# A change to a kernel

A Trainium2 kernel in Tile. Each change is traced through the code before it is run; then its result is given, and at the end why.

## The inputs

From the reference program:

~~~python
D_MODEL = 1024
BATCH = 1
SEQ = 1024
DEPTH = 1
CHUNK = 64
LEFT_CHUNKS = 8
BAND = (LEFT_CHUNKS + 1) * CHUNK
Q_BLOCK = 128
MLA_HEADS = 8
MLA_Q_RANK = 256
MLA_KV_RANK = 128
MLA_NOPE = 64
MLA_ROPE = 32
MLA_QK = MLA_NOPE + MLA_ROPE
MLA_V = 64
ROPE_THETA = 10000.0
CA_HEADS = 8
CA_HEAD_DIM = 64
REL_CLIP = 128
D_MIX = MLA_HEADS * MLA_V + CA_HEADS * CA_HEAD_DIM
D_IN = MLA_Q_RANK + MLA_KV_RANK + MLA_ROPE + 3 * CA_HEADS * CA_HEAD_DIM
D_FF = 2816
CONV_WIDTH = 3
N_MOD = 6
EPS = 1e-6
NEG_INF = -1e30
kernel_name = "hybrid_mla_chunkband_convffn_adaln"
_drawn_inputs = setup_inputs
def setup_inputs(seed: int = 0) -> dict:
    key = jax.random.key(seed)
    ks = jax.random.split(key, 24)
    f32 = jnp.float32
    def nrm(k, shape, fan_in):
        return jax.random.normal(k, shape, f32) * (fan_in ** -0.5)
    def gain(k, shape):
        return 1.0 + 0.05 * jax.random.normal(k, shape, f32)
    L = DEPTH
    x = jax.random.normal(ks[0], (BATCH, SEQ, D_MODEL), f32)
    c = jax.random.normal(ks[1], (BATCH, D_MODEL), f32)
    offsets = jax.random.randint(ks[2], (BATCH, 1), 0, 4096, dtype=jnp.int32)
    positions = (offsets + jnp.arange(SEQ, dtype=jnp.int32)[None, :]).astype(jnp.int32)
    return {
        "x": x,
        "c": c,
        "positions": positions,
        "w_ada": nrm(ks[3], (L, D_MODEL, N_MOD * D_MODEL), D_MODEL),
        "b_ada": 0.02 * jax.random.normal(ks[4], (L, N_MOD * D_MODEL), f32),
        "g_attn_norm": gain(ks[5], (L, D_MODEL)),
        "w_in": nrm(ks[6], (L, D_MODEL, D_IN), D_MODEL),
        "g_q_latent": gain(ks[7], (L, MLA_Q_RANK)),
        "g_kv_latent": gain(ks[8], (L, MLA_KV_RANK)),
        "w_q_up": nrm(ks[9], (L, MLA_Q_RANK, MLA_HEADS * MLA_QK), MLA_Q_RANK),
        "w_kv_up": nrm(ks[10], (L, MLA_KV_RANK, MLA_HEADS * (MLA_NOPE + MLA_V)), MLA_KV_RANK),
        "g_mla_q": gain(ks[11], (L, MLA_QK)),
        "g_mla_k": gain(ks[12], (L, MLA_QK)),
        "g_ca_q": gain(ks[13], (L, CA_HEAD_DIM)),
        "g_ca_k": gain(ks[14], (L, CA_HEAD_DIM)),
        "rel_bias": 0.5 * jax.random.normal(ks[15], (L, CA_HEADS, 2 * REL_CLIP + 1), f32),
        "w_out": nrm(ks[16], (L, D_MIX, D_MODEL), D_MIX),
        "g_mlp_norm": gain(ks[17], (L, D_MODEL)),
        "w_up": nrm(ks[18], (L, D_MODEL, 2 * D_FF), D_MODEL),
        "conv_w": nrm(ks[19], (L, CONV_WIDTH, 2 * D_FF), CONV_WIDTH),
        "conv_b": 0.02 * jax.random.normal(ks[20], (L, 2 * D_FF), f32),
        "w_down": nrm(ks[21], (L, D_FF, D_MODEL), D_FF),
    }
def setup_inputs(seed=0):
    import zlib
    import numpy as np
    out = dict(_drawn_inputs(seed))
    spreads = {}
    factors = {'g_attn_norm': 8.0,
     'g_q_latent': 8.0,
     'g_kv_latent': 5.771,
     'g_mla_q': 8.0,
     'g_mla_k': 8.0,
     'g_ca_q': 8.0,
     'g_ca_k': 8.0,
     'conv_b': 18.254,
     'g_mlp_norm': 6.295}
    for name, (base, spread) in spreads.items():
        noise = np.random.default_rng([zlib.crc32(name.encode()), seed]).standard_normal(out[name].shape)
        drawn = base * np.exp(spread * noise) if base else spread * noise
        out[name] = __import__('jax').numpy.asarray(drawn.astype(out[name].dtype))
    for name, factor in factors.items():
        out[name] = (out[name] * factor).astype(out[name].dtype)
    return out
~~~

## The kernel

This version passes the check below. Parts that the changes do not touch are left out, as marked.

~~~python
import math
from contextlib import ExitStack
import numpy as np
import concourse.bacc as bacc
import concourse.bass as bass
import concourse.tile as tile
from concourse import mybir
from concourse.bass_utils import run_bass_kernel_spmd
from concourse.masks import make_identity
F32 = mybir.dt.float32
F32R = mybir.dt.float32r
F16 = mybir.dt.float16
# ... lines 13 to 18 left out
MUL, ADD, SUB, MIN, MAX = ALU.mult, ALU.add, ALU.subtract, ALU.min, ALU.max
P = 128
D = 1024
S = 1024
NT = S // P
ND = D // P
# ... lines 25 to 28 left out
QR, KVR, ROPE, NOPE, VD = 256, 128, 32, 64, 64
QK = NOPE + ROPE
HD = 64
NM = QR + KVR + ROPE
GRP = 2
GSTEP, LAG = 2, 4
# ... lines 35 to 41 stand in the diff
C_INV, C_RQ, C_RK = 79, 95, 127
C_RB = 159
C_CV = 167
NC_PACK = C_CV + 44 * 4
TWO_PI = 2.0 * math.pi
MAGIC = 12582912.0
def _grid(x, q):
    return round(x / q) * q
def layer_kernel(ctx, tc, I, out):
    nc = tc.nc
# ... lines 52 to 59 stand in the diff
        elif eng == "p":
            pool.tensor_scalar(o, i, 1.0, 0.0, op0=MUL, op1=ADD)
        else:
            dve.tensor_copy(o, i)
    def lo_of(eng, o, i, hi):
        (pool if eng == "p" else dve).tensor_tensor(o, i, f32(hi), op=SUB)
    cst = ctx.enter_context(tc.tile_pool(name="cst", bufs=1))
    dram = ctx.enter_context(tc.tile_pool(name="dram", bufs=1, space=bass.MemoryType.DRAM))
    oT_d = dram.tile([ND, P, S], F32, name="oT_d")
    part_d = dram.tile([NT, P, D], F32, name="part_d")
    ga_d = dram.tile([P, D], F32, name="ga_d")
    x1_d = dram.tile([NT, P, D], F32, name="x1_d")
    g_d = dram.tile([NF, P, S], F32, name="g_d")
# ... lines 73 to 78 stand in the diff
    pool.memset(ones[:], 1.0)
    nhalf = cst.tile([P, 1], F32, name="nhalf")
    pool.memset(nhalf[:], -0.5)
    modT = cst.tile([P, 4, ND], F32, name="modT")
    cs = cst.tile([P, ND], F32, name="cs")
    act.activation(cs[:], pk[:, C_C:C_C + ND], AF.Silu)
    gk_ca = cst.tile([P, 1], F32, name="gk_ca")
    dve.scalar_tensor_tensor(gk_ca[:], pk[:, C_CAQ:C_CAQ + 1], -(HD ** -0.5),
                             pk[:, C_CAK:C_CAK + 1], op0=MUL, op1=MUL)
    gk_m = cst.tile([P, 1], F32, name="gk_m")
    dve.scalar_tensor_tensor(gk_m[:QK], pk[:QK, C_MQ:C_MQ + 1], -(QK ** -0.5),
                             pk[:QK, C_MK:C_MK + 1], op0=MUL, op1=MUL)
    dve.memset(gk_m[NOPE:QK], -(QK ** -0.5))
    def rsqrt_mean(r, ss, n, cols=None):
        sc = ss if cols is None else ss[:, cols]
        pool.tensor_scalar(sc, sc, 1.0 / n, EPS, op0=MUL, op1=ADD)
        pool.tensor_tensor(r, ss, nhalf[:].to_broadcast(list(r.shape)), op=ALU.pow)
    right = tc.tile_pool(name="hw", bufs=1, side="right")
    hw = right.__enter__()
    att_pg = tc.tile_pool(name="apg", bufs=1, side="left")
    apg = att_pg.__enter__()
# ... lines 100 to 103 left out
    psA = tc.tile_pool(name="psA", bufs=1, space=PSUM)
    ps = psA.__enter__()
    startp = tc.tile_pool(name="start", bufs=1, side="left")
    st = startp.__enter__()
    def rtile(name, shape=(P, 512), dt=F32):
        return apg.tile(list(shape), dt, name=name, tag="R", bufs=4)
    def qtile(name):
        return apg.tile([P, 512], F32, name=name, tag="sq", bufs=2)
    def atile(name):
        return apg.tile([P, 256], F32, name=name, tag="A", bufs=3)
    def pgtile(shape, dt, name):
        return apg.tile(shape, dt, name=name, tag="pg", bufs=6)
    def gemm3(pt, pairs, start=True, stop=True):
        n = len(pairs)
        for i, (sh, sl, mh, ml) in enumerate(pairs):
            pe.matmul(pt, sh, mh, start=(start and i == 0), stop=False)
            pe.matmul(pt, sh, ml, start=False, stop=False)
            pe.matmul(pt, sl, mh, start=False, stop=(stop and i == n - 1))
    trail = []
    def gemm3_f(pt, pairs, step=GSTEP):
# ... lines 124 to 132 left out
    def load_w(name, src, ncol, he="a", ssw=None):
        tiles = []
        for k in range(ND):
            if ncol <= 256:
                w = hw.tile([P, 2, 256], F32R, name=f"{name}s{k}", tag="ws", bufs=16)
                hi, lo = w[:, 0, :ncol], w[:, 1, :ncol]
            else:
                wh = hw.tile([P, 512], F32R, name=f"{name}h{k}", tag="ws", bufs=16)
                wl = hw.tile([P, 512], F32R, name=f"{name}l{k}", tag="ws", bufs=16)
                hi, lo = wh[:, :ncol], wl[:, :ncol]
            for c0 in range(0, ncol, 256):
                c = slice(c0, min(c0 + 256, ncol))
                raw = hw.tile([P, 256], F32, name=f"{name}r{k}_{c0}", tag="wr", bufs=3)
                rw = raw[:, :c.stop - c0]
                sp.dma_start(rw, src[:, k, c])
                if ssw is not None:
                    junk = qtile(f"{name}j{k}")
                    act.activation(junk[:, :c.stop - c0], rw, AF.Square, accum_out=ssw[:, k:k + 1])
                hi_of(he, hi[:, c], rw)
                lo_of("p", lo[:, c], rw, hi[:, c])
            tiles.append((hi, lo))
        return tiles
    xs = []
    ssx = cst.tile([P, NT], F32, name="ssx")
    rx = cst.tile([P, NT], F32, name="rx")
    for t in range(NT):
        xt = pgtile([P, D], F32, f"x{t}") if t < 4 else st.tile([P, D], F32, name=f"x{t}", tag="x", bufs=4)
        sp.dma_start(xt[:], I["x"][t * P:(t + 1) * P, :])
# ... lines 161 to 169 stand in the diff
        junk = st.tile([P, D], mybir.dt.bfloat16, name=f"xj{t}", tag="hv", bufs=2)
# ... lines 171 to 223 stand in the diff
            dve.tensor_scalar(o, o, MAGIC, None, op0=SUB)
            return o
        def fma(n, c, b):
            o = T()
            dve.scalar_tensor_tensor(o, n, c, b, op0=MUL, op1=ADD)
# ... lines 229 to 232 left out
        def reduce(src):
            n = rnd(src, 1.0 / TWO_PI)
            r = fma(n, -p1, src)
            r = fma(n, -p2, r)
            return fma(n, -p3, r)
        pf = cst.tile([P, NT], F32, name="pf")
        dve.tensor_copy(pf[:], pos_i[:])
        ang = T()
        dve.tensor_tensor(ang, pf[:].unsqueeze(2).to_broadcast([P, NT, 16]),
                          pk[:, C_INV:C_INV + 16].unsqueeze(1).to_broadcast([P, NT, 16]), op=MUL)
        nh = rnd(ang, 2.0 ** -20)
        rem = fma(nh, -(2.0 ** 20), ang)
        nm = rnd(rem, 2.0 ** -8)
        lo = fma(nm, -(2.0 ** 8), rem)
        tot = reduce(lo)
        for n, w in ((nh, 2.0 ** 20), (nm, 2.0 ** 8)):
            c = w - round(w / TWO_PI) * TWO_PI
            c1 = _grid(c, 2.0 ** -9)
            x = T()
            dve.tensor_scalar(x, n, c1, None, op0=MUL)
            x = fma(n, c - c1, reduce(x))
            y = T()
# ... lines 255 to 258 left out
        sn, cn, cl, c2, cl2 = T(), T(), T(), T(), T()
        dve.tensor_scalar(cl, tot, pi_s, -pi_s, op0=MIN, op1=MAX)
        act.activation(sn, cl, AF.Sin)
        dve.tensor_scalar(c2, tot, math.pi / 2, None, op0=ADD)
        dve.tensor_scalar(cl2, reduce(c2), pi_s, -pi_s, op0=MIN, op1=MAX)
        act.activation(cn, cl2, AF.Sin)
        for tab, c0 in ((tabq, C_RQ), (tabk, C_RK)):
            for half, trig in ((0, cn), (1, sn)):
                for j in range(2):
                    o = half * 32 + j * 16
                    dve.tensor_tensor(tab[:, :, o:o + 16], trig,
# ... lines 270 to 275 stand in the diff
    vscale = {}
    def pow2_scale(nm, ssw, b2, n, fac):
        t = cst.tile([P, 3, ND], F32, name=f"vs{nm}")
        dve.tensor_tensor(t[:, 0, :n], ssw, b2, op=MUL)
        pt = ps.tile([P, 512], F32, name=f"vsp{nm}", tag="mm", bufs=2)
        pe.matmul(pt[:, :n], ones[:], t[:, 0, :n], start=True, stop=True)
        dve.tensor_reduce(t[:, 1, 0:1], pt[:, :n], axis=AX.X, op=ADD)
        dve.tensor_scalar(t[:, 1, 0:1], t[:, 1, 0:1], fac, 1e-30, op0=MUL, op1=ADD)
        pool.tensor_tensor(t[:, 1, 1:2], t[:, 1, 0:1], nhalf[:], op=ALU.pow)
        ab = cst.tile([P, 2], F32, name=f"vab{nm}")
        dve.tensor_scalar(t[:, 2, 0:1].bitcast(I32), t[:, 1, 1:2].bitcast(I32), 0x7F800000, None, op0=ALU.bitwise_and)
        dve.reciprocal(t[:, 2, 1:2], t[:, 2, 0:1])
        dve.tensor_scalar(t[:, 2, 1:2], t[:, 2, 1:2], 1.0001, None, op0=MUL)
        dve.tensor_scalar(t[:, 2, 1:2].bitcast(I32), t[:, 2, 1:2].bitcast(I32), 0x7F800000, None, op0=ALU.bitwise_and)
        dve.tensor_scalar(ab[:, 0:1], t[:, 2, 0:1], VSCALE, None, op0=MUL)
        dve.tensor_scalar(ab[:, 1:2], t[:, 2, 1:2], 1.0 / VSCALE, None, op0=MUL)
        return ab[:, 0:1], ab[:, 1:2]
    hb = cst.tile([P, ND], F32, name="hb")
    dve.tensor_tensor(hb[:], modT[:, 1, :], modT[:, 1, :], op=MUL)
    hb2 = cst.tile([P, ND], F32, name="hb2")
    dve.tensor_tensor(hb2[:], modT[:, 0, :], modT[:, 0, :], op=MUL)
    dve.scalar_tensor_tensor(hb[:], hb[:], 1.0 / D, hb2[:], op0=MUL, op1=ADD)
    gb2 = cst.tile([P, 1], F32, name="gb2")
    dve.tensor_tensor(gb2[:], pk[:, C_GKL:C_GKL + 1], pk[:, C_GKL:C_GKL + 1], op=MUL)
    def qk_norm(src_psum, nm, qn, j0):
        raw = rtile(f"raw{nm}")
        act.activation(raw[:], src_psum, AF.Copy)
        sq = qtile(f"sq{nm}")
        act.activation(sq[:], raw[:], AF.Square)
        ss = cst.tile([P, 8], F32, name=f"ss{nm}", tag="ss", bufs=4)
        r = cst.tile([P, 8], F32, name=f"r{nm}", tag="rr", bufs=4)
        dve.tensor_reduce(ss[:], sq[:].rearrange("p (a b) -> p a b", a=8), axis=AX.X, op=ADD)
        rsqrt_mean(r[:], ss[:], HD)
        pool.tensor_tensor(qn[:, j0:j0 + 2, :].rearrange("p t (a b) -> p (t a) b", a=4),
                           raw[:].rearrange("p (a b) -> p a b", a=8),
                           r[:].unsqueeze(2).to_broadcast([P, 8, HD]), op=MUL)
    def proj2(pt, t0, w, ncol):
        for i in range(2):
            h, j = divmod(t0 + i, 4)
            sl = slice(j * P, (j + 1) * P)
# ... lines 316 to 321 stand in the diff
            qns[p, h] = pgtile([P, 4, 256], F32, f"qn{p}_{h}")
        for t in range(0, NT, 2):
            pt = ps.tile([P, 512], F32, name=f"ipq{p}_{t}", tag="mm", bufs=2)
            yield from proj2(pt, t, w, 256)
            qk_norm(pt[:], f"{p}_{t}", qns[p, t // 4], t % 4)
# ... lines 327 to 346 stand in the diff
            qk_norm(qk0[h][:, j * 256:(j + 2) * 256], f"0_{4 * h + j}", qns[0, h], j)
    def f_ada():
        for m in (2, 3, 4):
            for n in range(4):
                acc = atile(f"aacc{m}_{n}")
                c0 = m * D + n * 256
                for k in range(ND):
                    w = atile(f"aw{m}_{n}_{k}")
                    sp.dma_start(w[:], I["w_ada"][k * P:(k + 1) * P, c0:c0 + 256])
                    if k == 0:
                        dve.tensor_scalar(acc[:], w[:], cs[:, 0:1], None, op0=MUL)
                    else:
                        dve.scalar_tensor_tensor(acc[:], w[:], cs[:, k:k + 1], acc[:], op0=MUL, op1=ADD)
                    if k % 2 and k < ND - 1:
# ... lines 361 to 363 left out
                pt = ps.tile([P, 512], F32, name=f"p_ada{m}_{n}", tag="mm", bufs=2)
                if m == 2:
                    gate_bcast(pt[:, :256], acc, c0, 256, atile)
# ... lines 367 to 384 left out
    def rope_apply(o, x, tab, t, nh, tmp, eng=pool):
# ... lines 386 to 393 left out
    def f_m():
        w = load_w("wm_", I["w_m"], NM)
        lat = {}
        for t in range(NT):
            h, j = divmod(t, 4)
            sl = slice(j * P, (j + 1) * P)
            pt = ps.tile([P, 512], F32, name=f"mp_{t}", tag="mm", bufs=2)
# ... lines 401 to 417 left out
            if j == 3:
                for b in range(3):
                    ptt = ps.tile([P, 512], F32, name=f"lt_ps{h}_{b}", tag="T", bufs=TB)
                    for jj in range(4):
                        pe.transpose(ptt[:, jj * P:(jj + 1) * P], lat[4 * h + jj][:, b * P:(b + 1) * P], ident[:])
                    pg = pgtile([P, 2, 512], F32R, f"latT{h}_{b}")
# ... lines 424 to 428 left out
    G = {}
    def g4(shape, dt, name):
        return G["4"].tile(shape, dt, name=name, tag="G4", bufs=8)
    def g3(shape, dt, name):
        return G["3"].tile(shape, dt, name=name, tag="G3", bufs=16)
    mq, mk, mv = {}, {}, {}
    def vtile(name):
        return apg.tile([P, 512], F32, name=name, tag="v16", bufs=6)
# ... lines 437 to 441 left out
    def f_up(gr):
        if gr == 0:
            right.__exit__(None, None, None)
            for i in "4v3":
                G["cm" + i] = tc.tile_pool(name="gp" + i, bufs=1, side="right", reuse_waits="tile")
# ... lines 447 to 449 left out
        for k in range(2):
            w = g4([P, 2, 512], F32R, f"wq{gr}_{k}")
            hi_of("a", w[:, 0, :384], raws[k][:, :384])
            lo_of("p", w[:, 1, :384], raws[k][:, :384], w[:, 0, :384])
            wq.append(w)
        raw = raws[2]
        ssw = cst.tile([P, 1], F32, name=f"sswm{gr}")
        junk = qtile(f"wkj{gr}")
        act.activation(junk[:, 0:256].rearrange("p (a b) -> p a b", a=4),
                       raw[:].rearrange("p (a b) -> p a b", a=4)[:, :, NOPE:], AF.Square, accum_out=ssw[:])
        vscale["m", gr] = pow2_scale(f"m{gr}", ssw[:], gb2[:], 1, float(KVR))
        sc = vscale["m", gr][0]
        wk = g4([P, 2, 512], F32R, f"wk{gr}")
        hi_of("a", wk[:, 0], raw[:])
        lo_of("p", wk[:, 1], raw[:], wk[:, 0])
        for t in range(NT):
            h, j = divmod(t, 4)
            sl = slice(j * P, (j + 1) * P)
            if t == 3 and gr == 0:
                fetch_up(1)
            if t == 5 and gr == 1:
                fetch_wo(4, 0)
# ... lines 472 to 478 stand in the diff
            rq = rtile(f"uqr{gr}_{t}")
            act.activation(rq[:, :384], pt[:, :384], AF.Copy)
            sq = qtile(f"usq{gr}_{t}")
            act.activation(sq[:, :384], rq[:, :384], AF.Square)
            ss = cst.tile([P, 8], F32, name=f"uss{gr}_{t}", tag="ss", bufs=4)
            r = cst.tile([P, 8], F32, name=f"ur{gr}_{t}", tag="rr", bufs=4)
            dve.tensor_reduce(ss[:, 0:4], sq[:, :384].rearrange("p (a b) -> p a b", a=4), axis=AX.X, op=ADD)
            pt = ps.tile([P, 512], F32, name=f"ku{gr}_{t}", tag="mm", bufs=2)
            yield from gemm3_f(pt[:], [(latT[2, h][:, 0, sl], latT[2, h][:, 1, sl], wk[:, 0], wk[:, 1])])
            p4 = pt[:].rearrange("p (a b) -> p a b", a=4)
            raw = rtile(f"kraw{gr}_{t}")
            r3 = raw[:, :256].rearrange("p (a b) -> p a b", a=4)
            act.activation(r3, p4[:, :, 0:NOPE], AF.Copy)
            s3 = raw[:, 256:512].rearrange("p (a b) -> p a b", a=4)
            act.activation(s3, r3, AF.Square)
            dve.tensor_reduce(ss[:, 4:8], s3, axis=AX.X, op=ADD)
# ... lines 495 to 502 stand in the diff
            rope_apply(q_t[:, :, NOPE:], q_t[:, :, NOPE:], tabq, t, 4, rq[:, 0:256])
            k_t = mk[gr, t // 2][:, t % 2]
            dve.tensor_tensor(k_t[:, :, 0:NOPE], r3, r[:, 4:8].unsqueeze(2).to_broadcast([P, 4, NOPE]), op=MUL)
            dve.tensor_tensor(k_t[:, :, NOPE:], kr[:, t:t + 1, :].to_broadcast([P, 4, ROPE]),
                              r[:, 4:8].unsqueeze(2).to_broadcast([P, 4, ROPE]), op=MUL)
    def fetch_wo(k0, n):
        r = wo_raw[k0, n] = [vtile(f"wor{k}_{n}") for k in range(k0, k0 + 4)]
        for i in range(4):
            sp.dma_start(r[i][:], I["w_out"][(k0 + i) * P:(k0 + i + 1) * P, n * 512:(n + 1) * 512])
    def split_wo(k0, n, he, le):
        ws = []
        for i, raw in enumerate(wo_raw.pop((k0, n))):
            w = g4([P, 2, 512], F32R, f"wo{k0 + i}_{n}")
            hi_of(he, w[:, 0], raw[:])
            lo_of(le, w[:, 1], raw[:], w[:, 0])
            ws.append(w)
        return ws
    def f_oca():
# ... lines 521 to 527 left out
        for s in range(2 * NT):
# ... lines 529 to 535 left out
            pt = ps.tile([P, 512], F32, name=f"oc{t}_{n}", tag="mm", bufs=2)
            yield from gemm3_f(pt[:], [(hi[:, k], lo[:, k], ws[n][k][:, 0], ws[n][k][:, 1]) for k in range(4)])
            o = qtile(f"co{t}_{n}")
            act.activation(o[:], pt[:], AF.Copy)
            sp.dma_start(part_d[t][:, n * 512:(n + 1) * 512], o[:])
            if t == 5:
                ws.append(split_wo(4 * (1 - n), 1 - n, "a", "p"))
            lo = nxt
        fetch_wo(0, 1)
        wo.append(ws[2])
    wo, wo_raw, up_raw = [], {}, {}
    def qk_page(src, name, rows, tag, bufs, gain):
        pt = ps.tile([P, 512], F32, name=f"{name}_ps", tag="T", bufs=TB)
        for j in range(4):
            pe.transpose(pt[:rows, j * P:(j + 1) * P], src(j), ident[:])
        pg = at.tile([P, 2, 512], F32R, name=name, tag=tag, bufs=bufs)
        if gain is None:
            act.activation(pg[:rows, 0], pt[:rows], AF.Copy)
            dve.tensor_tensor(pg[:rows, 1], pt[:rows], f32(pg[:rows, 0]), op=SUB)
        else:
# ... lines 556 to 564 stand in the diff
            qpg, kpgs = u.pages()
            bias = u.bias() if u.band else None
# ... lines 567 to 574 stand in the diff
                n1 = n - n0
                c0 = 512 - n0 if n1 else 0
                segs = [(c0, lo * P, n0, 0)] if n0 else []
# ... lines 578 to 588 stand in the diff
                m = cst.tile([P, 1], F32, name=f"m{nm}", tag="m", bufs=4)
                if u.band:
                    if i >= 4:
                        dve.memset(sv[64:128, 0:64], BIG)
                    w = min(n, 256)
                    if n > 256:
                        m0 = cst.tile([P, 1], F32, name=f"m0{nm}", tag="m0", bufs=4)
                        dve.tensor_reduce(m0[:], sv[:, :n - 256], axis=AX.X, op=MIN)
                        init = m0[:]
                    else:
                        init = 3e38
                    dve.tensor_tensor_reduce(sv[:, n - w:n], sv[:, n - w:n], bias[:, 256 - w:256], 1.0, init,
                                             ADD, MIN, accum_out=m[:])
                else:
                    dve.memset(sv[0:64, n - 64:n], BIG)
                    dve.tensor_reduce(m[:], sv, axis=AX.X, op=MIN)
                pieces = [(0, n)] if n <= 640 else [(0, 512), (512, n)]
                if n <= 640:
# ... lines 607 to 651 stand in the diff
        sp.dma_start(b[:], I["bias"][hd])
        dve.tensor_scalar(b[:], b[:], pk[:, C_RB + hd:C_RB + hd + 1], -1.0, op0=SUB, op1=MUL)
        dve.memset(b[0:64, 192:256], BIG)
        biases[hd] = b
    pages = {}
    def ca_unit(p, g, o):
        def prep():
# ... lines 659 to 670 stand in the diff
        u.needv = [f"v{p // 2}"]
        return u
    def mla_unit(gr, hh, g):
        o = hh % 2
        def prep():
# ... lines 676 to 684 stand in the diff
        u.needv = []
        return u
    fillers = [("v0", f_v(0)), ("qk1", f_qk(1)), ("qk2", f_qk(2)), ("v1", f_v(1)), ("qk3", f_qk(3)),
               ("m", f_m()), ("up0", f_up(0)), ("up1", f_up(1)), ("oca", f_oca())]
    done = set()
    side = [f_ada()]
    nside = [0]
    def fill_step():
        while fillers:
            key, gen = fillers[0]
            try:
                c = next(gen)
            except StopIteration:
                done.add(key)
                fillers.pop(0)
                continue
            if key not in ("v0", "up0", "up1", "oca"):
                nside[0] += c
                while nside[0] > 2000:
                    nside[0] -= 2000
                    next(side[0], None)
            return c
        return None
    def need(keys):
        for k in keys:
            while k not in done:
                fill_step()
# ... lines 712 to 714 left out
    def pace(cost, ratio):
        debt[0] += cost * ratio
        while debt[0] > 0:
            c = fill_step()
            if c is None:
                debt[0] = 0.0
                return
            debt[0] -= c
# ... lines 723 to 728 stand in the diff
            if i % 4 == 0:
                need(u.need)
                u.prep()
            pace(u.scores(i), R_CA if u.band else R_MLA)
        if n >= DEPTH:
# ... lines 734 to 736 left out
            pace(u.values(i), R_CA if u.band else R_MLA)
    need(["oca"])
    for _ in side[0]:
        pass
    wo.append(split_wo(0, 1, "a", "v"))
# ... lines 742 to 744 left out
    G["cm3"].__exit__(None, None, None)
    G["cmv"].__exit__(None, None, None)
# ... lines 747 to 759 left out
        pt = ps2.tile([P, 512], F32, name=f"ht_ps2_{k}_{h}", tag="hT", bufs=2)
# ... lines 761 to 765 left out
    def bpage(nm, k, v, le):
        pg = hpools[-1].tile([P, 2, 512], F32R, name=f"{nm}_{k}")
# ... lines 768 to 785 left out
        pt = ps2.tile([P, 1024], F32, name=f"op{t}", tag="op", bufs=3)
# ... lines 787 to 810 left out
    def mt(tag, shape, name, dt=F32):
        return mp["a" if tag in ("raw", "w2") else "b"].tile(list(shape), dt, name=name, tag=tag, bufs=MB[tag])
    def split(src, nm, tag="ws"):
# ... lines 814 to 817 left out
    def product(pt, w, b):
        for k in range(4):
            sh, sl = w[:, 0, k * P:(k + 1) * P], w[:, 1, k * P:(k + 1) * P]
            pg = B[b, k]
# ... lines 822 to 858 left out
    def gate_row():
# ... lines 860 to 867 left out
        for k in range(ND):
            cur, nxt = nxt, load(k + 1) if k + 1 < ND else None
            for h in range(2):
                acc = gmbc[:, h * 512:(h + 1) * 512]
# ... lines 872 to 877 left out
        for h in range(2):
            acc = gmbc[:, h * 512:(h + 1) * 512]
# ... lines 880 to 928 left out
    for h in range(2):
        wide = [bank(n, f"dn{n}_{h}", 2) for n in ("p27", "p34")]
# ... lines 931 to 933 left out
        for j in range(NF):
# ... lines 935 to 943 left out
            for t in range(4):
                sh, sl = g[:, 0, t * P:(t + 1) * P], g[:, 1, t * P:(t + 1) * P]
# ... lines 946 to 962 left out
def _inputs(a):
# ... lines 964 to 970 left out
    def rep(v):
        return np.broadcast_to(v[None, :], (P, v.shape[0]))
    inv = np.array([1.0, 0.5623413324356079, 0.3162277638912201, 0.17782793939113617, 0.10000000149011612,
                    0.05623413249850273, 0.03162277489900589, 0.017782794311642647, 0.009999999776482582,
                    0.005623413249850273, 0.003162277629598975, 0.0017782794311642647, 0.0010000000474974513,
                    0.000562341301701963, 0.0003162277571391314, 0.00017782794020604342], np.float32)
    rb = f("rel_bias")
    cw, cb = f("conv_w"), f("conv_b")
    conv = np.stack([cw[0], cw[1], cw[2], cb], 0).reshape(4, 44, P).transpose(2, 1, 0).reshape(P, 176)
    pack = np.concatenate([
        cols(a["c"][0]), cols(f("g_attn_norm")), cols(f("g_mlp_norm")), cols(f("b_ada")),
        cols(f("g_q_latent")), cols(f("g_kv_latent")),
        np.tile(f("g_ca_q"), 2)[:, None], np.tile(f("g_ca_k"), 2)[:, None],
        pad(f("g_mla_q")), pad(f("g_mla_k")), rep(inv),
        rep(f("g_mla_q")[NOPE:]), rep(f("g_mla_k")[NOPE:]), rep(rb[:, 256]), conv], axis=1)
    q, kk = np.arange(P)[:, None], np.arange(256)[None, :]
    idx = np.clip(q + P - kk, -128, 128) + 128
    w_in = f("w_in")
    ca = w_in[:, NM:].reshape(ND, P, 3, 4, 2, HD)
# ... lines 990 to 998 stand in the diff
        "w_qu": f("w_q_up").reshape(2, P, 2, 384).transpose(2, 1, 0, 3),
        "w_kvu": f("w_kv_up").reshape(P, 2, 512).transpose(1, 0, 2),
        "w_out": f("w_out"),
        "w_up": f("w_up").reshape(ND, P, 2 * NF, P).transpose(2, 1, 0, 3),
        "w_down": f("w_down"),
    }
    return {k: np.ascontiguousarray(v) for k, v in d.items()}
def build(arrays):
    nc = bacc.Bacc("TRN2", target_bir_lowering=False, num_devices=1)
    I = {k: nc.dram_tensor(k, v.shape, mybir.dt.from_np(v.dtype), kind="ExternalInput").ap()
         for k, v in arrays.items()}
    out = nc.dram_tensor("out_0_dram", (S, D), F32, kind="ExternalOutput").ap()
    with tile.TileContext(nc, schedule_with_timeline_sim=True) as tc, ExitStack() as ctx:
        layer_kernel(ctx, tc, I, out)
    return nc
def kernel(x, c, positions, w_ada, b_ada, g_attn_norm, w_in, g_q_latent, g_kv_latent, w_q_up, w_kv_up,
           g_mla_q, g_mla_k, g_ca_q, g_ca_k, rel_bias, w_out, g_mlp_norm, w_up, conv_w, conv_b, w_down):
    arrays = _inputs({k: np.asarray(v) for k, v in locals().items()})
# ... lines 1017 to 1019 left out
~~~

## The check

Each version is built for the chip and then run in the instruction-level simulator with its race detector on. The run must end, and the outputs must be finite and agree with the reference within bounds. A version can fail by a data race, a semaphore race, a deadlock, NaN or inf, wrong values, a read of memory that it has not written, or a refusal by the build. The simulator fills memory that was never written with NaN and refuses most reads of bytes that still belong to an earlier tile. Tile gives a tile its slot at its first write; tiles of one tag take their slots in the order in which the code first writes them, while other ready work may be reordered; a deadlock over slots is found when the kernel is built.

## Change 1, to the kernel above

~~~diff
--- before.py
+++ after.py
@@ -35,7 +35,10 @@
 DEPTH = 3
 OFF_S, OFF_P, OFF_V = 400, 200, 200
 P_BUFS, HL_BUFS, PT_BUFS, TB = 3, 3, 3, 1
-LOGP, VSCALE = 15 * math.log(2.0), 2.0 ** 14
+MODE_C = "1111"
+MODE_M = "1111"
+PSCALE, VSCALE = 2.0 ** 15, 2.0 ** 14
+VLO, VW = 66, 130
 R_CA, R_MLA = 1.9, 0.5
 C_C, C_GA, C_GM, C_B, C_GQL, C_GKL = 0, 8, 16, 24, 72, 74
 C_CAQ, C_CAK, C_MQ, C_MK = 75, 76, 77, 78
@@ -52,8 +55,6 @@
     pe, act, dve, pool, sp = nc.tensor, nc.scalar, nc.vector, nc.gpsimd, nc.sync
     def f32(ap):
         return ap.bitcast(F32)
-    def scale_pool(o, i, s):
-        pool.tensor_scalar(o, i, s, 1.0, op0=MUL, op1=MUL)
     def hi_of(eng, o, i):
         if eng == "a":
             act.activation(o, i, AF.Copy)
@@ -73,6 +74,7 @@
     pk = cst.tile([P, NC_PACK], F32, name="pk")
     sp.dma_start(pk[:], I["pack"])
     pos_i = cst.tile([P, NT], I32, name="pos_i")
+    sp.dma_start(pos_i[:], I["pos"])
     ident = cst.tile([P, P], F32, name="ident")
     make_identity(nc, ident)
     ones = cst.tile([P, P], F32, name="ones")
@@ -161,9 +163,15 @@
         xs.append(xt)
     wada = []
     def load_ada(d):
-        w = st.tile([P, ND, 2, P], F32, name=f"adaw_{d}", tag="wa", bufs=2)
-        sp.dma_start(w[:], I["w_ada_a"][d])
-        wada.append(w)
+        for i in range(2):
+            w = st.tile([P, D], F32, name=f"adaw_{d}_{i}", tag="wa", bufs=5)
+            sp.dma_start(w[:], I["w_ada_a"][d, i])
+            wada.append(w)
+    csb = st.tile([P, D], F32, name="csb")
+    sp.dma_start(csb[:], I["c_rep"])
+    act.activation(csb[:], csb[:], AF.Silu)
+    bsc = st.tile([P, ND], F32, name="bsc")
+    dve.tensor_scalar(bsc[:], pk[:, C_B + 8:C_B + 16], 1.0, None, op0=ADD)
     load_ada(0)
     for t in range(NT):
         xt = xs[t]
@@ -171,53 +179,12 @@
         act.activation(junk[:], xt[:], AF.Square, accum_out=ssx[:, t:t + 1])
         rsqrt_mean(rx[:, t:t + 1], ssx[:, t:t + 1], D)
         dve.tensor_scalar(xt[:], xt[:], rx[:, t:t + 1], None, op0=MUL)
-    def mod_transpose(src, k, h, row, pspool, psum_tag, pb, hpool, tag, tmp, nbuf, veng, leng):
-        pt = pspool.tile([P, 512], F32, name=f"ht_ps{row}_{k}_{h}", tag=psum_tag, bufs=pb)
-        for j in range(4):
-            pe.transpose(pt[:, j * P:(j + 1) * P], src(j), ident[:])
-        pg = hpool.tile([P, 2, 512], F32R, name=f"hT{row}_{k}_{h}", tag=tag, bufs=nbuf)
-        a, b = modT[:, row, k:k + 1], modT[:, row + 1, k:k + 1]
-        act.activation(pg[:, 0], pt[:], AF.Identity, scale=a, bias=b)
-        v = tmp.tile([P, 512], F32, name=f"hv{row}_{k}_{h}", tag="hv", bufs=2)
-        if veng == "a":
-            act.activation(v[:], pt[:], AF.Identity, scale=a, bias=b)
-        else:
-            dve.tensor_scalar(v[:], pt[:], a, b, op0=MUL, op1=ADD)
-        (dve if leng == "v" else pool).tensor_tensor(pg[:, 1], v[:], f32(pg[:, 0]), op=SUB)
-        return pg
-    hT = {}
-    wqk = load_w("wq0_", I["w_qk"][0], 256)
-    qk0 = [ps.tile([P, 1024], F32, name=f"qk0_{i}", tag="S", bufs=2) for i in range(2)]
-    for d in range(ND):
-        if d + 1 < ND:
-            load_ada(d + 1)
-        w = wada[d]
-        acc = apg.tile([P, 2, P], F32, name=f"adacc_{d}", tag="A", bufs=3)
-        dve.tensor_scalar(acc[:], w[:, 0], cs[:, 0:1], None, op0=MUL)
-        for k in range(1, ND):
-            dve.scalar_tensor_tensor(acc[:], w[:, k], cs[:, k:k + 1], acc[:], op0=MUL, op1=ADD)
-        pt = ps.tile([P, 512], F32, name=f"p_ada{d}", tag="mm", bufs=2)
-        for i in range(2):
-            pe.matmul(pt[:, i:i + 1], acc[:, i, :], ones[:, 0:1], start=True, stop=True)
-        tmp = cst.tile([P, 1], F32, name=f"adat{d}", tag="adat", bufs=2)
-        dve.tensor_scalar(tmp[:], pt[:, 0:1], pk[:, C_B + 8 + d:C_B + 9 + d], 1.0, op0=ADD, op1=ADD)
-        dve.tensor_tensor(modT[:, 0, d:d + 1], tmp[:], pk[:, C_GA + d:C_GA + d + 1], op=MUL)
-        dve.tensor_tensor(modT[:, 1, d:d + 1], pt[:, 1:2], pk[:, C_B + d:C_B + d + 1], op=ADD)
-        for h in range(2):
-            hT[d, h] = mod_transpose(lambda j: xs[4 * h + j][:, d * P:(d + 1) * P], d, h, 0, ps, ("T", "pv")[h], 1,
-                                     hw, "hT", st, 16, "a", "v" if h else "p")
-        for t in range(NT):
-            h, j = divmod(t, 4)
-            sl = slice(j * P, (j + 1) * P)
-            gemm3(qk0[h][:, j * 256:(j + 1) * 256],
-                  [(hT[d, h][:, 0, sl], hT[d, h][:, 1, sl]) + wqk[d]], start=(d == 0 and j % 2 == 0), stop=(d == ND - 1 and j % 2 == 1))
     def rope_tables():
-        sp.dma_start(pos_i[:], I["pos"])
-        buf = [st.tile([P, 8, NT, 16], F32, name=f"rt{i}", tag="x", bufs=4) for i in range(8)]
-        cnt = [0]
+        buf = [apg.tile([P, 4, NT, 16], F32, name=f"rt{i}", tag="v16", bufs=6) for i in range(6)]
+        cnt = [-1]
         def T():
             cnt[0] += 1
-            return buf[(cnt[0] - 1) // 8][:, (cnt[0] - 1) % 8]
+            return buf[cnt[0] // 4 % 6][:, cnt[0] % 4]
         def rnd(src, q):
             o = T()
             dve.tensor_scalar(o, src, q, MAGIC, op0=MUL, op1=ADD)
@@ -270,6 +237,39 @@
                                       pk[:, c0 + j * 16:c0 + j * 16 + 16].unsqueeze(1)
                                       .to_broadcast([P, NT, 16]), op=MUL)
     rope_tables()
+    def mod_transpose(src, k, h, row, pspool, psum_tag, pb, hpool, tag, tmp, nbuf, heng, leng):
+        pt = pspool.tile([P, 512], F32, name=f"ht_ps{row}_{k}_{h}", tag=psum_tag, bufs=pb)
+        for j in range(4):
+            pe.transpose(pt[:, j * P:(j + 1) * P], src(j), ident[:])
+        pg = hpool.tile([P, 2, 512], F32R, name=f"hT{row}_{k}_{h}", tag=tag, bufs=nbuf)
+        a, b = modT[:, row, k:k + 1], modT[:, row + 1, k:k + 1]
+        v = tmp.tile([P, 512], F32, name=f"hv{row}_{k}_{h}", tag="hv", bufs=2)
+        if heng == "a":
+            act.activation(pg[:, 0], pt[:], AF.Identity, scale=a, bias=b)
+        act.activation(v[:], pt[:], AF.Identity, scale=a, bias=b)
+        if heng != "a":
+            hi_of(heng, pg[:, 0], v[:])
+        lo_of(leng, pg[:, 1], v[:], pg[:, 0])
+        return pg
+    hT = {}
+    wqk = load_w("wq0_", I["w_qk"][0], 256)
+    qk0 = [ps.tile([P, 1024], F32, name=f"qk0_{i}", tag="S", bufs=2) for i in range(2)]
+    for d in range(ND):
+        if d + 1 < ND:
+            load_ada(d + 1)
+        tmp = cst.tile([P, 1], F32, name=f"adat{d}", tag="adat", bufs=2)
+        for i, (init, o) in enumerate(((bsc[:, d:d + 1], tmp[:]), (pk[:, C_B + d:C_B + d + 1], modT[:, 1, d:d + 1]))):
+            w = wada[2 * d + i]
+            dve.tensor_tensor_reduce(w[:], w[:], csb[:], 1.0, init, MUL, ADD, accum_out=o)
+        dve.tensor_tensor(modT[:, 0, d:d + 1], tmp[:], pk[:, C_GA + d:C_GA + d + 1], op=MUL)
+        for h in range(2):
+            hT[d, h] = mod_transpose(lambda j: xs[4 * h + j][:, d * P:(d + 1) * P], d, h, 0, ps, ("T", "pv")[h], 1,
+                                     hw, "hT", st, 16, "ap"[h], "pv"[h])
+        for t in range(NT):
+            h, j = divmod(t, 4)
+            sl = slice(j * P, (j + 1) * P)
+            gemm3(qk0[h][:, j * 256:(j + 1) * 256],
+                  [(hT[d, h][:, 0, sl], hT[d, h][:, 1, sl]) + wqk[d]], start=(d == 0 and j % 2 == 0), stop=(d == ND - 1 and j % 2 == 1))
     startp.__exit__(None, None, None)
     att = tc.tile_pool(name="att", bufs=1, side="left", reuse_waits="tile")
     at = att.__enter__()
@@ -316,6 +316,11 @@
             yield from gemm3_f(pt[:, i * ncol:(i + 1) * ncol],
                                [(hT[k, h][:, 0, sl], hT[k, h][:, 1, sl]) + w[k] for k in range(ND)])
     qns, vts = {}, {}
+    def v_tile(pool_, shape, name, tag, bufs):
+        v = pool_.tile(shape, F16, name=name, tag=tag, bufs=bufs)
+        flat = v[:].rearrange("p a b c -> p (a b) c")
+        dve.memset(flat[:, :, 64:65], 1.0)
+        return v
     def f_qk(p):
         w = load_w(f"wq{p}_", I["w_qk"][p], 256)
         for h in range(2):
@@ -327,20 +332,21 @@
     def f_v(pp):
         ssw = cst.tile([P, ND], F32, name=f"ssw{pp}")
         w = load_w(f"wv{pp}_", I["w_v"][pp], 256, ssw=ssw)
-        vscale["c", pp] = pow2_scale(f"c{pp}", ssw[:], hb[:], ND, 2.0 * D)
-        sc = vscale["c", pp][0]
         for t in range(0, NT, 2):
             h, j = divmod(t, 4)
             if j == 0:
                 for i in range(2):
-                    vts[2 * pp + i, h] = apg.tile([P, 4, 2, 2, 64], F16, name=f"v{2 * pp + i}_{h}", tag="v16", bufs=6)
+                    vts[2 * pp + i, h] = v_tile(apg, [P, 4, 2, VW], f"v{2 * pp + i}_{h}", "v16", 6)
             pt = ps.tile([P, 512], F32, name=f"ipv{pp}_{t}", tag="mm", bufs=2)
             yield from proj2(pt, t, w, 256)
+            if t == 0:
+                vscale["c", pp] = pow2_scale(f"c{pp}", ssw[:], hb[:], ND, 2.0 * D)
+                sc = vscale["c", pp][0]
             for i in range(2):
                 vt = vts[2 * pp + i, h][:, j:j + 2]
                 src = pt[:].rearrange("p (t q a b) -> p t q a b", t=2, q=2, a=2)[:, :, i]
-                act.activation(vt[:, :, :, 0, :], src, AF.Copy, scale=sc)
-                dve.scalar_tensor_tensor(vt[:, :, :, 1, :], src, sc, vt[:, :, :, 0, :], op0=MUL, op1=SUB)
+                act.activation(vt[:, :, :, 0:64], src, AF.Copy, scale=sc)
+                dve.scalar_tensor_tensor(vt[:, :, :, VLO:VW], src, sc, vt[:, :, :, 0:64], op0=MUL, op1=SUB)
     for h in range(2):
         qns[0, h] = pgtile([P, 4, 256], F32, f"qn0_{h}")
         for j in range(0, 4, 2):
@@ -472,7 +478,7 @@
             if t % 2 == 0:
                 mq[gr, t // 2] = g3([P, 2, 4, QK], F32, f"qn{gr}_{t}")
                 mk[gr, t // 2] = g3([P, 2, 4, QK], F32, f"kn{gr}_{t}")
-                mv[gr, t // 2] = G["v"].tile([P, 2, 4, 2, 64], F16, name=f"vt{gr}_{t}", tag="Gv", bufs=8)
+                mv[gr, t // 2] = v_tile(G["v"], [P, 2, 4, VW], f"vt{gr}_{t}", "Gv", 8)
             pt = ps.tile([P, 512], F32, name=f"qu{gr}_{t}", tag="mm", bufs=2)
             yield from gemm3_f(pt[:, :384], [(latT[k, h][:, 0, sl], latT[k, h][:, 1, sl], wq[k][:, 0, :384], wq[k][:, 1, :384])
                                 for k in range(2)])
@@ -495,8 +501,8 @@
             dve.tensor_tensor(ss[:, 4:8], ss[:, 4:8], ssr[:, t:t + 1].to_broadcast([P, 4]), op=ADD)
             rsqrt_mean(r[:], ss[:], QK)
             v_t = mv[gr, t // 2][:, t % 2]
-            act.activation(v_t[:, :, 0, :], p4[:, :, NOPE:], AF.Copy, scale=sc)
-            dve.scalar_tensor_tensor(v_t[:, :, 1, :], p4[:, :, NOPE:], sc, v_t[:, :, 0, :], op0=MUL, op1=SUB)
+            act.activation(v_t[:, :, 0:64], p4[:, :, NOPE:], AF.Copy, scale=sc)
+            dve.scalar_tensor_tensor(v_t[:, :, VLO:VW], p4[:, :, NOPE:], sc, v_t[:, :, 0:64], op0=MUL, op1=SUB)
             q_t = mq[gr, t // 2][:, t % 2]
             dve.tensor_tensor(q_t, rq[:, :384].rearrange("p (a b) -> p a b", a=4),
                               r[:, 0:4].unsqueeze(2).to_broadcast([P, 4, QK]), op=MUL)
@@ -556,9 +562,34 @@
             act.activation(pg[:rows, 0], pt[:rows], AF.Copy, scale=gain)
             dve.scalar_tensor_tensor(pg[:rows, 1], pt[:rows], gain, f32(pg[:rows, 0]), op0=MUL, op1=SUB)
         return pg
+    def k_pair(src, name):
+        pt = ps.tile([P, 512], F32, name=f"{name}_ps", tag="T", bufs=TB)
+        for j in range(4):
+            pe.transpose(pt[:, j * P:(j + 1) * P], src(j), ident[:])
+        pg = at.tile([P, 2, 512], F32R, name=name, tag="K", bufs=3)
+        for o in range(2):
+            a, b = (slice(64, 128), slice(0, 64)) if o else (slice(0, 64), slice(64, 128))
+            act.activation(pg[a, o], pt[a], AF.Copy, scale=gk_ca[a])
+            dve.scalar_tensor_tensor(pg[b, o], pt[a], gk_ca[a], f32(pg[a, o]), op0=MUL, op1=SUB)
+        return pg
+    def q_pair(src, name):
+        pt = ps.tile([P, 512], F32, name=f"{name}_ps", tag="T", bufs=TB)
+        for j in range(4):
+            pe.transpose(pt[:, j * P:(j + 1) * P], src(j), ident[:])
+        pgs = []
+        for o in range(2):
+            a, b = (slice(64, 128), slice(0, 64)) if o else (slice(0, 64), slice(64, 128))
+            pg = at.tile([P, 2, 512], F32R, name=f"{name}{o}", tag="Q", bufs=2)
+            act.activation(pg[a, 0], pt[a], AF.Copy)
+            dve.tensor_tensor(pg[a, 1], pt[a], f32(pg[a, 0]), op=SUB)
+            copy_q(pg[b], f32(pg[a]))
+            pgs.append(pg)
+        return pgs
+    def copy_q(o, x):
+        pool.tensor_scalar(o, x, 1.0, None, op0=MUL)
     class Unit:
-        def __init__(u, nm, base, rows, pages, vst, g, band, bias, odd, dst_d, vs):
-            u.nm, u.base, u.rows, u.pages, u.vst, u.g = nm, base, rows, pages, vst, g
+        def __init__(u, nm, pages, vst, g, band, bias, odd, dst_d, vs):
+            u.nm, u.pages, u.vst, u.g = nm, pages, vst, g
             u.band, u.bias, u.odd, u.dst_d, u.vs = band, bias, odd, dst_d, vs
             u.pt = {}
         def scores(u, i):
@@ -567,8 +598,6 @@
             lo = max(0, i - 4) if u.band else 0
             n = (i - lo + 1) * P
             nm = f"{u.nm}_{i}"
-            if i % 4 == 0:
-                u.rsum = cst.tile([P, 4], F32, name=f"rs{nm}", tag="rsum", bufs=4)
             with tc.high_priority(offset=OFF_S):
                 s = ps.tile([P, 1024], F32, name=f"s{nm}", tag="S", bufs=2)
                 n0 = max(0, min(4, i + 1) - lo) * P
@@ -578,11 +607,14 @@
                 if n1:
                     segs.append((512, max(lo, 4) * P - 512, n1, 1))
                 q = slice((i % 4) * P, (i % 4 + 1) * P)
-                rs_ = slice(u.base, u.base + u.rows)
                 for a in range(2):
                     for c, ko, w, kh in segs:
+                        if u.band:
+                            last = pe.matmul(s[:, c:c + w], qpg[:, a, q], kpgs[kh][:, u.odd, ko:ko + w],
+                                             start=(a == 0), stop=(a == 1))
+                            continue
                         for b in range(2 - a):
-                            last = pe.matmul(s[:, c:c + w], qpg[rs_, a, q], kpgs[kh][rs_, b, ko:ko + w],
+                            last = pe.matmul(s[:, c:c + w], qpg[:QK, a, q], kpgs[kh][:QK, b, ko:ko + w],
                                              start=(a == 0 and b == 0), stop=(a == 1))
                 trail.append(last.ins)
                 sv = s[:, c0:c0 + n]
@@ -607,45 +639,56 @@
                     pr = at.tile([P, 640], F32, name=f"P{nm}", tag="P", bufs=P_BUFS)
                 else:
                     pr = pgtile([P, 1024], F32, f"P{nm}")
-                dve.tensor_scalar(m[:], m[:], LOGP, None, op0=ADD)
-                act.activation(pr[:, :n], sv, AF.Exp, bias=m[:], scale=-1.0, accum_out=u.rsum[:, i % 4:i % 4 + 1])
+                act.activation(pr[:, :n], sv, AF.Exp, bias=m[:], scale=-1.0)
             with tc.high_priority(offset=OFF_P):
                 u.pt[i] = []
                 for x, (p0, p1) in enumerate(pieces):
                     w = p1 - p0
                     hl = at.tile([P, 1280], F16, name=f"hl{nm}_{x}", tag="HL", bufs=HL_BUFS)
                     pp = pr[:, p0:p1]
-                    act.activation(hl[:, :w], pp, AF.Copy)
-                    dve.tensor_tensor(hl[:, w:2 * w], pp, hl[:, :w], op=SUB)
+                    cnt[0] += 1
+                    mode = (MODE_C if u.band else MODE_M)[cnt[0] % 4]
+                    if mode in "13":
+                        pool.tensor_scalar(hl[:, :w], pp, PSCALE, 1.0, op0=MUL, op1=MUL)
+                    else:
+                        act.activation(hl[:, :w], pp, AF.Copy, scale=PSCALE)
+                    if mode in "01":
+                        dve.scalar_tensor_tensor(hl[:, w:2 * w], pp, PSCALE, hl[:, :w], op0=MUL, op1=SUB)
+                    else:
+                        pool.scalar_tensor_tensor(hl[:, w:2 * w], pp, PSCALE, hl[:, :w], op0=MUL, op1=SUB)
                     tt = at.tile([P, 10, P], F16, name=f"PT{nm}_{x}", tag="PT", bufs=PT_BUFS)
                     sp.dma_start_transpose(tt[:, :2 * w // P, :], hl[:, :2 * w])
                     u.pt[i].append((tt, lo + p0 // P, w // P))
-            return sum(3 * max(107, w / 2.4) for _, _, w, _ in segs)
+            return sum((2 if u.band else 3) * max(107, w / 2.4) for _, _, w, _ in segs)
         def values(u, i):
             if i % 4 == 0:
-                u.pv = ps.tile([P, 512], F32, name=f"pv{u.nm}_{u.g}", tag="pv", bufs=1)
-            c = slice((i % 4) * P, (i % 4 + 1) * P)
+                u.pv = ps.tile([P, 4, VLO], F32, name=f"pv{u.nm}_{u.g}", tag="pv", bufs=1)
+            c = i % 4
             todo = [(lo + j, tt[:, h * nk + j, :]) for tt, lo, nk in u.pt[i] for j in range(nk) for h in range(2)]
             with tc.high_priority(offset=OFF_V):
-                for x, (j, mov) in enumerate(todo):
-                    last = pe.matmul(u.pv[:, c], u.vst(j), mov, start=(x == 0), stop=(x == len(todo) - 1))
+                for x, (j, pr) in enumerate(todo):
+                    end = x == len(todo) - 1
+                    v = u.vst(j)
+                    wide = (u.pv[:, c, 0:65], v[:, 0:65])
+                    low = (u.pv[:, c, 0:64], v[:, VLO:VW])
+                    for y, (o, m) in enumerate((low, wide) if end else (wide, low)):
+                        last = pe.matmul(o, pr, m, start=(x == 0 and y == 0), stop=(end and y == 1))
                 trail.append(last.ins)
                 if i % 4 == 3:
+                    ri = cst.tile([P, 4], F32, name=f"ri{u.nm}_{u.g}", tag="ri", bufs=2)
+                    dst = at.tile([P, 4, 64], F32, name=f"o{u.nm}_{u.g}", tag="o", bufs=2)
+                    dve.reciprocal(ri[:], u.pv[:, :, 64])
+                    dve.scalar_tensor_tensor(dst[:], u.pv[:, :, 0:64], vscale[u.vs][1],
+                                             ri[:].unsqueeze(2).to_broadcast([P, 4, 64]), op0=MUL, op1=MUL)
+                    pt = ps.tile([P, 512], F32, name=f"ot{u.nm}_{u.g}", tag="T", bufs=TB)
+                    for j in range(4):
+                        pe.transpose(pt[:64, j * P:(j + 1) * P], dst[:, j], ident[:])
                     sb = at.tile([P, 512], F32, name=f"sb{u.nm}_{u.g}", tag="sb", bufs=1)
-                    dst = at.tile([P, 512], F32, name=f"o{u.nm}_{u.g}", tag="o", bufs=1)
-                    r0, r1 = (slice(64, 128), slice(0, 64)) if u.odd else (slice(0, 64), slice(64, 128))
-                    inv = vscale[u.vs][1]
-                    ri = cst.tile([P, 4], F32, name=f"ri{u.nm}_{u.g}", tag="ri", bufs=2)
-                    dve.reciprocal(ri[:], u.rsum[:])
-                    rb = ps.tile([P, 512], F32, name=f"rb{u.nm}_{u.g}", tag="T", bufs=TB)
-                    for j in range(4):
-                        pe.matmul(rb[:, j * P:(j + 1) * P], ri[:, j:j + 1].to_broadcast([P, P]), ident[:],
-                                  start=True, stop=True)
-                    act.activation(sb[r0], u.pv[r1], AF.Copy, scale=inv[r1])
-                    dve.scalar_tensor_tensor(dst[r0], u.pv[r0], inv[r0], sb[r0], op0=MUL, op1=ADD)
-                    dve.tensor_tensor(dst[r0], dst[r0], rb[r0], op=MUL)
-                    sp.dma_start(u.dst_d[r0, u.g * 512:(u.g + 1) * 512], dst[r0])
-            return 56 * len(todo)
+                    r0 = slice(64, 128) if u.odd else slice(0, 64)
+                    act.activation(sb[:64], pt[:64], AF.Copy)
+                    sp.dma_start(u.dst_d[r0, u.g * 512:(u.g + 1) * 512], sb[:64])
+            return 2 * 62 * len(todo)
+    cnt = [0]
     biases = {}
     def load_bias(hd):
         b = apg.tile([P, 256], F32, name=f"bias{hd}", tag="bias", bufs=2)
@@ -659,12 +702,12 @@
             if g == 0:
                 load_bias(2 * p + o)
             if o == 0:
-                q = qk_page(lambda j: qns[p, g][:, j, 0:128], f"q{p}_{g}", P, "Q", 2, None)
-                k = qk_page(lambda j: qns[p, g][:, j, 128:256], f"k{p}_{g}", P, "K", 3, gk_ca[:])
-                pages["c", p, g] = (q, k)
-        u = Unit(f"c{p}{o}", 64 * o, 64,
-                 lambda: (pages["c", p, g][0], [pages["c", p, i][1] for i in range(g + 1)]),
-                 lambda j: vts[p, j // 4][:, j % 4, o].rearrange("p a b -> p (a b)"),
+                pages["k", p, g] = k_pair(lambda j: qns[p, g][:, j, 128:256], f"k{p}_{g}")
+                for i, pg in enumerate(q_pair(lambda j: qns[p, g][:, j, 0:128], f"q{p}_{g}")):
+                    pages["q", p, g, i] = pg
+        u = Unit(f"c{p}{o}",
+                 lambda: (pages["q", p, g, o], [pages["k", p, i] for i in range(g + 1)]),
+                 lambda j: vts[p, j // 4][:, j % 4, o],
                  g, True, lambda: biases[2 * p + o], o, oT_d[4 + p], ("c", p // 2))
         u.prep = prep
         u.need = [f"qk{p}"] if p else []
@@ -676,9 +719,9 @@
             q = qk_page(lambda j: mq[gr, (4 * g + j) // 2][:, j % 2, hh, :], f"mq{gr}{hh}_{g}", QK, "Q", 2, None)
             k = qk_page(lambda j: mk[gr, (4 * g + j) // 2][:, j % 2, hh, :], f"mk{gr}{hh}_{g}", QK, "K", 3, gk_m[:QK])
             pages[gr, hh, g] = (q, k)
-        u = Unit(f"m{gr}{hh}", 0, QK,
+        u = Unit(f"m{gr}{hh}",
                  lambda: (pages[gr, hh, g][0], [pages[gr, hh, i][1] for i in range(g + 1)]),
-                 lambda j: mv[gr, j // 2][:, j % 2, hh].rearrange("p a b -> p (a b)"),
+                 lambda j: mv[gr, j // 2][:, j % 2, hh],
                  g, False, None, o, oT_d[2 * gr + hh // 2], ("m", gr))
         u.prep = prep
         u.need = [f"up{gr}"] if g == 0 else ["up1"]
@@ -723,6 +766,8 @@
     units = [ca_unit(p, g, o) for p in range(4) for g in range(2) for o in range(2)]
     units += [mla_unit(gr, hh, g) for gr in range(2) for hh in range(4) for g in range(2)]
     tiles = [(u, i) for u in units for i in range(4 * u.g, 4 * u.g + 4)]
+    for _ in range(16):
+        fill_step()
     for n in range(len(tiles) + DEPTH):
         if n < len(tiles):
             u, i = tiles[n]
@@ -990,9 +1035,9 @@
     qk = ca[:, :, :2].transpose(3, 1, 0, 2, 4, 5).reshape(4, P, ND, 256)
     v = ca[:, :, 2].reshape(ND, P, 2, 256).transpose(2, 1, 0, 3)
     wa = f("w_ada")
-    wa_a = np.stack([wa[:, D:2 * D], wa[:, :D]], 1).reshape(ND, P, 2, ND, P).transpose(3, 1, 0, 2, 4)
+    wa_a = np.stack([wa[:, D:2 * D], wa[:, :D]], 1).reshape(D, 2, ND, P).transpose(2, 1, 3, 0)
     d = {
-        "pack": pack, "pos": np.ascontiguousarray(a["positions"][0].reshape(NT, P).T),
+        "c_rep": rep(a["c"][0]), "pack": pack, "pos": np.ascontiguousarray(a["positions"][0].reshape(NT, P).T),
         "x": a["x"][0], "w_ada": wa, "b_ada": a["b_ada"],
         "bias": rb[:, idx],
         "w_qk": qk, "w_v": v, "w_ada_a": wa_a, "w_m": w_in[:, :NM].reshape(ND, P, NM).transpose(1, 0, 2),
~~~

### Trace

1. The hunks in order.
- Constants: LOGP gives way to PSCALE, VLO=66, VW=130 and two mode strings. `scale_pool` is removed.
- `pos_i` is loaded early.
- adaLN weights: `[P, D]` tiles, tag "wa", bufs 5, plus `csb` and `bsc` in `st`.
- Rope scratch moves to tag "v16" as a ring of 24 sub-slots, and runs before the projection loop.
- `mod_transpose` gets an engine choice for the hi half. The adaLN sums become `tensor_tensor_reduce`.
- `v_tile`: 130-wide V with a ones column. `pow2_scale` moves after the first projection.
- `k_pair`, `q_pair` and `copy_q` are new; band scores use two matmuls.
- P is scaled when it is split. PV is transposed: `u.pv` is `[P, 4, 66]`, tag "pv".
- The ends of the units change, 16 filler steps run first, and `w_ada_a` and `c_rep` change on the host.

2. adaLN values. The host array is reshaped `(D, 2, ND, P)` and transposed `(2,1,3,0)`, giving [d, i, column, k]. So `I["w_ada_a"][d, i]` is `[P, D]` with w[p,k] = wa[k, block i, 128d+p], and block 0 is columns D:2D. `csb` holds silu(c) along the free axis on every partition. For i=0 the seed is `bsc` = b[8+d]+1 and the sum goes to `tmp`. For i=1 the seed is pk[C_B+d] and the sum goes to modT row 1. The removed lines formed the same sums. The call form, with out equal to in0 and an AP seed, matches the attention call with `init = m0[:]`. Both tensor inputs start at partition 0.

3. Indices and slots of "wa". `load_ada(0)` appends entries 0 and 1; trip d appends 2d+2 and 2d+3 before reading `wada[2 * d + i]`. Trip 0 reads 0,1; trip 3 reads 6,7; trip 7 reads 14,15 and loads nothing. At most four tiles are needed together against five slots.

4. Does the rope ring overwrite a live value? From cnt=-1: ang=0, nh=1, rem=2, nm=3, lo=4, `reduce` 5 to 8, so tot=8. Loop trip one: x=9, reduce 10 to 13, fma=14, y=15. Lines 255 to 258 are left out; one `reduce` there, after the loop, would use 23 to 26. Trip two: x=16, reduce 17 to 20, fma=21, y=22. Index 24 lands on ang and 25 on nh, both dead. The last read of nm (slot 3) is by fma 21, before index 27 reuses it. The final five, 27 to 31, and a reduce 32 to 35 stay within 24 of tot. Reuse lies inside one tile, so it is ordered by tracked accesses. On the printed lines nothing live is lost; the unseen lines could add up to six scratch results a trip before nm suffers.

5. Rope inputs: `pos_i` is loaded at the top and `pk` earlier. The six "v16" tiles are first written in order (indices 0, 4, 8, 12, 16, 20) and release when rope ends, before any V tile needs a slot.

6. `mod_transpose`. h=0: ACT writes hi and v, Pool subtracts. h=1: ACT writes v, Pool rounds it into pg, DVE subtracts. Pool reads only `v` and `pg`, both SBUF, so the skill's PSUM page rule that GpSimd cannot touch PSUM holds.

7. V layout. f_v's tile is [P,4,2,130]; `vt` is [P,2,2,130] and `src[:, :, i]` is [P,2,2,64], which match. Columns 0:64 are hi, 64 is ones from `memset`, 66:130 are lo; 65 is never read. MLA's `v_t` is [P,4,130] and matches `p4[:, :, NOPE:]`. `sc` is bound at t==0 before its use. Its matmul takes the second "mm" slot while `pt` holds the first, and that slot frees at `tensor_reduce`, so no cycle forms.

8. Can the `memset`, now the first write, deadlock? v2_1 and v3_1 reuse the slots of v0_0 and v1_0, so p=0's values must come first. A projection is about 24*107*8 = 20.5k, so v1 reaches t=4 near 72k. p=0's 16 tiles earn roughly 43k by the new returned costs times 1.9. The values of p=0 therefore precede that request in code order, with the 16 initial steps counted.

9. Band scores. In `k_pair` with o=1, a=64:128 and b=0:64: pg[a,1]=hi, and pg[b,1]=lo of the same head. With o=0 the halves swap. All of both planes is written. `q_pair` writes hi and lo on rows a, then `copy_q(pg[b], f32(pg[a]))` duplicates them on rows b. The 128-row product for a=0 is q_hi·(K_hi+K_lo), and for a=1 q_lo·(K_hi+K_lo). Segments sit in separate banks, each with one start and one stop.

10. Are the partition shifts legal? DVE reads `pt[a]`, `gk_ca[a]` and `pg[a, o]` at one start partition and writes at b. The VectorE page's quadrant hazard concerns two SBUF inputs in different quadrants; here inputs agree. ACT in the passing code already moved between halves (`sb[r0]` from `u.pv[r1]`). For Pool the Trainium skill gives core ownership of partitions but does not say that input and output must share them. Starts are 0 and 64. This remains the least supported operand.

11. Q slots. Each CA prep with o=0 takes both "Q" slots, and the second was last read by the preceding unit's scores, which precede the prep in code. While `q_pair` holds the single "T" slot, those scores need only S slots, then P, HL and PT slots released by values of about a dozen tiles earlier. Those need older `ot` transposes, which stand earlier in T's order. No cycle. K with three slots still covers pages g=0,1 plus one new.

12. PV accumulation. Tile i=0 has todo=2: x=0 gives wide start=True over 0:65, low start=False; x=1 gives low, then wide with stop=True. i=3 has eight entries, with the same ends. All four c groups share a bank; the PSUM page says a start clears bits over the bank, not data. Group c is finished before c+1 starts, because values(i) issues whole and TensorE writes land in order. The clear therefore hits only closed sums. Column offsets 0, 66, 132, 198 stay within 512.

13. Scale. Exp now gives at most 1; hi is at most 32768, inside fp16. Column 64 sums (hi+lo)·1, so PSCALE cancels in the quotient and vscale[1] undoes V's factor. The product has one PSUM tensor and one SBUF broadcast. Output `dst[:, j]` is [128,64], transposed to [64,128]; ACT copies it and the DMA stores it to rows r0. `cnt = [0]` is bound before any call of `scores`.

14. Space. `st`: x 16384 + wa 20480 + csb 4096 + hv 4096 + bsc 32 = 45088 bytes. Its successor `at`: 8192+12288+3*7680+2048+2048 = 47616, as before, and it too coexists with `hw`. Growth elsewhere is 192 bytes for v16 and 256 for Gv. The total cannot be formed. PSUM: mm 2, S 4, T 1, pv 1 = 8 banks.

15. First fillers: `trail` is empty for them. It had one entry at most at the first pace before, with LAG 4, so the unseen generator already met a short list.

16. Weighing. No printed line leads to a fault. The riskiest new access is the shared-bank PV accumulation, closed by `start=(x == 0 and y == 0)` on the wide product with the groups run in sequence. The remaining doubts are Pool's shift of partitions in `copy_q`, the few hundred bytes of growth and the left-out rope lines. The forecast is a pass.

Verdict before the run: it passes the check (chance of passing: 77 in 100).

### Result

The version deadlocked.

~~~text
DeadlockException: Deadlock detected!
Tile otc21_1_4823 (needed by I-4824, InstMatmult from kernel.py::685) is waiting for a slot of tag 'T' of pool 'psA' (bufs=1); all of that tag's slots are held by lt_ps1_2_4692.
Tile latT1_2_4697 (needed by I-4698, InstActivation from kernel.py::431) is waiting for a slot of tag 'pg' of pool 'apg' (bufs=6); all of that tag's slots are held by latT0_0_4190, latT0_1_4198, latT0_2_4206, latT1_0_4661, latT1_1_4689, qn3_1_3058.
Tile wo6_0_5733 (needed by I-5734, InstActivation from kernel.py::60) is waiting for a slot of tag 'G4' of pool 'gp4' (bufs=8); all of that tag's slots are held by wk0_4737, wk1_5271, wo4_0_5727, wo5_0_5730, wq0_0_4714, wq0_1_4717, wq1_0_5248, wq1_1_5251.
Tile wor5_1_5843 (needed by I-5847, InstDMACopy from kernel.py::517) is waiting for a slot of tag 'v16' of pool 'apg' (bufs=6); all of that tag's slots are held by v3_0_2418, v3_1_2754, wor4_1_5842, wor6_0_5557, wor7_0_5558, wqr1_2_4912.
Tile oc31_0_5462 (needed by I-5464, InstTensorScalarPtr from kernel.py::681) is waiting for a slot of tag 'o' of pool 'att' (bufs=2); all of that tag's slots are held by oc21_1_4820, oc30_0_5090.
If the tiles on a line above must be live at the same time, raise bufs= for their tag or give some of them another tag.
  line 1062, in kernel: nc = build(arrays)
  line 1056, in build: with tile.TileContext(nc, schedule_with_timeline_sim=True) as tc, ExitStack() as ctx:
~~~

## Trying a fix

Tag 'T' (bufs=1) is held by lt_ps1_2. Its copy into latT1_2 needs a 'pg' slot; five hold latT pages and the sixth holds qn3_1, whose last readers are the transposes of the prep of pair 3, g=1, at tile 56. Those come in T's order after otc21_1, which waits behind lt_ps1_2: a cycle. `return 2 * 62 * len(todo)` set it off: a pair's returned costs rise from about 17.3k to 21.9k, so `f_m` reaches t=7 near tile 50. The repair tried here orders trip 7 after that prep, whatever the pace. A wait in `f_m` does that and needs no seventh page. The same haste could start `f_oca` before the last chunk-band store to `oT_d`, which it likely reads, so it waits too.

~~~diff
--- before.py
+++ after.py
@@ -404,4 +404,6 @@
             h, j = divmod(t, 4)
             sl = slice(j * P, (j + 1) * P)
+            while t == NT - 1 and ("q", 3, 1, 0) not in pages:
+                yield None
             pt = ps.tile([P, 512], F32, name=f"mp_{t}", tag="mm", bufs=2)
             yield from gemm3_f(pt[:, :NM], [(hT[k, h][:, 0, sl], hT[k, h][:, 1, sl]) + w[k] for k in range(ND)])
@@ -525,4 +527,6 @@
         return ws
     def f_oca():
+        while ("c31", 1) not in done:
+            yield None
         ws = [split_wo(4, 0, "a", "p")]
         def fetch(s):
@@ -688,4 +692,5 @@
                     act.activation(sb[:64], pt[:64], AF.Copy)
                     sp.dma_start(u.dst_d[r0, u.g * 512:(u.g + 1) * 512], sb[:64])
+                    done.add((u.nm, u.g))
             return 2 * 62 * len(todo)
     cnt = [0]
@@ -742,4 +747,6 @@
                 fillers.pop(0)
                 continue
+            if c is None:
+                return None
             if key not in ("v0", "up0", "up1", "oca"):
                 nside[0] += c
~~~

latT1_2 is now written after the transposes that free qn3_1, so T's order has no cycle. A closed wait returns None, which `pace` already treats as an end of work; each `need` that passes a wait comes after it opens. No tile grows. The risks are the lat tiles held across the wait, left-out lines of `f_m` and `f_oca`, and wrong values or a second slot cycle that the build stopped short of. A pass is likelier than not. Chance of passing: 73 in 100.

The patched version passed the check.

The pass bears out the cycle. The patched version was not run on a chip. The wait in `f_m` cures the fault; it holds back all of trip 7, although only `latT1_2` needs it, so that overlap is given up. Neither wait was run alone, and the reason for the one in `f_oca` guesses at left-out lines. Trip 3 of `f_m` has no such wait: `latT0_2` needs the page of `qns[2, 0]`, and pacing alone orders that.

## Why change 1 failed

The rule that decides the case is in the check's text: tiles of one tag are first written in the order in which the code writes them, and a deadlock over slots is found when the kernel is built. Before the change only the pace protected these lines: `56 * len(todo)` kept the last latent pages behind the last chunk-band prep. No tracked dependency could supply that order, since the generators' interleaving fixes it.

On a chip. The build stops while the instructions are being ordered, so no program exists and nothing reaches a chip.

The trace in hindsight. Step 11 went wrong: "Those need older `ot` transposes, which stand earlier in T's order. No cycle." It counted only attention's users of "T". The printed `f_m` also takes it, `tag="T", bufs=TB`, and then asks for `pgtile([P, 2, 512], F32R, f"latT{h}_{b}")`. No step visited the "pg" tag. Its "about a dozen tiles earlier" is wrong too: with `PT_BUFS` at 3 and one piece for each chunk-band tile, a PT slot is released by the values of three tiles earlier.

Step 8 had the method: it set filler cost against attention's earnings, but only for "v16" at p=0. Its 43k recounts to about 41.7k for all of p=0's scores and values, a small slip. It also names the slot of v1_0, which pair 1 still reads; p=0's values release v0_0 and v0_1, which are the two slots that v2_1 and v3_1 need.

Step 1 passed over the changed return of `values`, although it more than doubles the credit per value and so moves when fillers take slots. Step 16's "No printed line leads to a fault" is false for the same reason, and the doubts it named have nothing to do with this cycle.

To carry over. When a cost constant that paces interleaved generators changes, recount at each later attention prep which filler tiles have been requested, and check every tag the two share, above all a one-slot PSUM tag held while a second tag is awaited.
